# A change to a kernel

A Trainium2 kernel in raw Bass. Each change is traced through the code before it is run; then its result is given, and at the end why.

## The inputs

From the reference program:

~~~python
D_MODEL = 2048
BATCH = 1
SEQ = 512
DEPTH = 2
N_MEM = 256
Q_BLOCK = 128
RMS_EPS = 1e-6
NEG_INF = -1e30
MAX_POS_OFFSET = 1024
S5_WIDTH = 1024
S5_GROUP = 16
S5_GROUPS = S5_WIDTH // S5_GROUP
S5_STATE = 64
S5_DT_MIN = 1e-3
S5_DT_MAX = 1e-1
FOX_HEADS = 8
FOX_HEAD_DIM = 128
FOX_WIDTH = FOX_HEADS * FOX_HEAD_DIM
FOX_FORGET_BIAS = 2.0
MEM_HEADS = 4
MEM_HEAD_DIM = 128
MEM_WIDTH = MEM_HEADS * MEM_HEAD_DIM
MLA_HEADS = 8
MLA_Q_RANK = 512
MLA_KV_RANK = 512
MLA_NOPE = 128
MLA_ROPE = 64
MLA_V = 128
MLA_WIDTH = MLA_HEADS * MLA_V
ROPE_THETA = 10000.0
NSA_HEADS = 8
NSA_KV_GROUPS = 2
NSA_HEAD_DIM = 128
NSA_WIDTH = NSA_HEADS * NSA_HEAD_DIM
NSA_KV = NSA_KV_GROUPS * NSA_HEAD_DIM
NSA_CMP_LEN = 32
NSA_CMP_STRIDE = 16
NSA_CMP_HIDDEN = 256
NSA_SLC_BLOCK = 64
NSA_SLC_TOPK = 16
NSA_WINDOW = 512
FORCE_SCORE = 1e6
T5_BUCKETS = 32
T5_MAX_DIST = 1024
N_EVEN = (DEPTH + 1) // 2
N_ODD = DEPTH // 2
EVEN_IN = sum(EVEN_SPLITS)
ODD_IN = sum(ODD_SPLITS)
~~~

The reference program's inputs, by name, type and shape:

~~~text
x: float32 [1, 512, 2048]
mem: float32 [1, 256, 2048]
positions: int32 [1, 512]
norm_g: float32 [2, 2048]
mem_norm_g: float32 [2048]
final_norm_g: float32 [2048]
t5_table: float32 [32, 8]
w_out: float32 [2, 2560, 2048]
mem_w_kv: float32 [2, 2048, 1024]
even_w_in: float32 [1, 2048, 7176]
s5_lam_re: float32 [1, 64, 64]
s5_lam_im: float32 [1, 64, 64]
s5_log_dt: float32 [1, 64]
s5_b_re: float32 [1, 64, 64, 16]
s5_b_im: float32 [1, 64, 64, 16]
s5_c_re: float32 [1, 64, 16, 64]
s5_c_im: float32 [1, 64, 16, 64]
s5_d: float32 [1, 64, 16]
s5_w_glu: float32 [1, 1024, 1024]
fox_b_f: float32 [1, 8]
odd_w_in: float32 [1, 2048, 6744]
mla_g_cq: float32 [1, 512]
mla_g_ckv: float32 [1, 512]
mla_w_uq: float32 [1, 512, 1536]
mla_w_ukv: float32 [1, 512, 2048]
nsa_cmp_pe: float32 [1, 2, 32, 128]
nsa_cmp_w1: float32 [1, 2, 4096, 256]
nsa_cmp_w2: float32 [1, 2, 256, 128]
~~~

## The kernel

This version passes the check below. Parts that the changes do not touch are left out, as marked.

~~~python
import numpy as np
import math
from contextlib import ExitStack
import concourse.bass as bass
from concourse import mybir
F32 = mybir.dt.float32
F32R = mybir.dt.float32r
I32 = mybir.dt.int32
BF16 = mybir.dt.bfloat16
ACT = mybir.ActivationFunctionType
ALU = mybir.AluOpType
AX = mybir.AxisListType.X
ds = bass.ds
P = 128
D = 2048
T = 512
# ... lines 17 to 22 left out
KD = D // P
MIX = 2560
KM = MIX // P
EPS = 1e-6
NEG = -1e30
RAW = 4
COLS = 512
def const_inputs():
    half = 32
# ... lines 32 to 41 left out
def build(nc, a):
    x, mem = a["x"][0], a["mem"][0]
    out = a["out"][0]
    with ExitStack() as ctx:
        def sb(name, shape, dt=F32):
            return ctx.enter_context(nc.sbuf_tensor(name, shape, dt))
        def sem(name):
            return ctx.enter_context(nc.semaphore(name))
# ... lines 50 to 59 left out
        wraw = sb("wraw", [P, RAW, 2, COLS])
        wsp = sb("wsp", [P, RAW, 2, 2, COLS], F32R)
        A = sb("A", [P, 40, T], F32R)
        stage = sb("stage", [P, 4, COLS])
        S = sb("S", [P, 16384])
        ident = sb("ident", [P, P])
        gcol = sb("gcol", [P, 3, KD])
        small = sb("small", [P, 64])
        def s_tile(o, k=1):
            return S[:, o:o + 512 * k]
        PS = ctx.enter_context(nc.psum_tensor("PS", [P, 8, 512], F32))
        w_loaded = [sem(f"w_loaded{i}") for i in range(RAW)]
        w_hi = sem("w_hi")
        w_lo = sem("w_lo")
        slot_used = sem("slot_used")
        banks_free = sem("banks_free")
        bank_done = sem("bank_done")
        stored = sem("stored")
        ident_ok = sem("ident_ok")
        mask_ok = sem("mask_ok")
        gains_in = sem("gains_in")
        gains_pe, gains_ok = sem("gains_pe"), sem("gains_ok")
# ... lines 82 to 88 stand in the diff
        rows_ok = sem("rows_ok")
        nt_pe = sem("nt_pe")
        nt_hi = sem("nt_hi")
        nt_lo = sem("nt_lo")
        mwk = a["mem_w_kv"]
        plan = []
        count = {"slot": 0, "bank": 0, "done": 0, "stored": 0}
        last_free = [None] * 4
        def job(name, w, k_tiles, chunks, cols=COLS, nf=4, mode="F", n=T, hi=0, lo=16, to_stage=True, parts=None, turned=(), spc=None):
            spc = spc or k_tiles // 2
# ... lines 99 to 122 left out
        OUT0B = job("OUT0B", a["w_out"][0][1024:MIX, :], KM - 8, 4, mode="T", hi=8, lo=KM + 8, to_stage=False)
        w_odd = a["odd_w_in"][0]
        O1 = job("O1", w_odd, KD, 13, turned=(6,), parts=[(0, 2, 0), (2, 5, 1088), (5, 7, 1088), (7, 8, 2136), (8, 10, -3008), (10, 12, -424), (12, 13, 88)])
# ... lines 126 to 129 left out
        OUT1B = job("OUT1B", a["w_out"][1][1024:MIX, :], KM - 8, 4, mode="T", hi=8, lo=KM + 8, to_stage=False)
# ... lines 131 to 135 left out
        def sp_slot(sp, j, c, s, n, q, rounds, early, part0):
# ... lines 137 to 139 left out
            if j is E2:
                sp.dma_start(gate_raw(q), j["w"]).then_inc(w_loaded[q], 16)
                return
            if j is O2:
                sp.dma_start(wraw[:, q, :, 0:64], j["w"][:, 2 * s:2 * s + 2, 1024:1088]).then_inc(w_loaded[q], 16)
                sp.dma_start(wraw[:, q, :, 64:88], j["w"][:, 2 * s:2 * s + 2, 4672:4696]).then_inc(w_loaded[q], 16)
                return
            if j is O1 and isinstance(c, int) and c in (5, 6):
                for half in range(2):
                    sp.dma_start(wraw[:, q, :, 256 * half:256 * half + 256],
                                 j["w"][:, 2 * s:2 * s + 2, ds(3648 + 512 * half + 256 * (c - 5), 256)]).then_inc(w_loaded[q], 16)
                return
            sp.dma_start(wraw[:, q, :, 0:j["cols"]],
                         j["w"][:, 2 * s:2 * s + 2, ds(col, j["cols"])]).then_inc(w_loaded[q], 16)
        def act_slot(act, j, n, q, rounds, early):
# ... lines 155 to 160 left out
            act.wait_ge(w_loaded[q], rounds * 16 + 16 * (1 + halves))
            if not early:
                act.wait_ge(slot_used, n - 3)
            if j is E2:
                nc.scalar.activation(gate_split(q, 0), gate_raw(q), ACT.Copy).then_inc(w_hi, 1)
                return
            nc.scalar.activation(wsp[:, q, 0, :, 0:j["cols"]], wraw[:, q, :, 0:j["cols"]], ACT.Copy).then_inc(w_hi, 1)
        def dve_slot(dve, j, n, q):
            dve.wait_ge(w_hi, n + 1)
            if j is E2:
                nc.vector.tensor_tensor(gate_split(q, 1), gate_raw(q), gate_split(q, 0).bitcast(F32), ALU.subtract).then_inc(w_lo, 1)
# ... lines 172 to 178 stand in the diff
                kk, f, i = m // (3 * nf), m // 3 % nf, m % 3
                if s == j["spc"] - 1 or (s == 0 and (j is OUT0A or j is OUT1A)):
# ... lines 181 to 187 stand in the diff
                elif kk == 0 and s == 0 and i == 0 and free[f] is not None:
                    pe.wait_ge(banks_free, free[f])
                if j["name"][:3] == "mem":
                    tile, o = (24 if ap == j["lo"] else 32) + kt // 2, kt % 2 * NMEM
                else:
                    tile, o = ap + kt, 0
                if turned:
                    lhs = A[:, tile, o + f * P:o + f * P + P]
                    rhs = wsp[:, q, wp, kk, :]
                    dst = PS[:, bank + f, :]
                else:
                    lhs = wsp[:, q, wp, kk, f * P:f * P + min(P, j["cols"])]
                    rhs = A[:, tile, o:o + j["n"]]
                    dst = PS[0:min(P, j["cols"]), bank + f, 0:j["n"]]
                mm = nc.tensor.matmul(dst, lhs, rhs, start=(s == 0 and kk == 0 and i == 0),
                                      stop=(s == j["spc"] - 1 and kk == 1 and i == 2))
                if s == j["spc"] - 1 and kk == 1 and i == 2 and f < nf - 1:
                    mm.then_inc(bank_done, 1)
                if m == 6 * nf - 1:
                    mm.then_inc(slot_used, 1)
        def pe_slot(pe, j, c, s, n, q, free, bank=0):
            pe_part(pe, j, c, s, n, q, free, bank, 0, 6 * j["nf"])
        def chunk_slots(j, c):
            for s in range(j["spc"]):
                base = j["slot0"] + s
                if isinstance(c, int):
                    n = base + c * j["spc"]
                    yield s, n, n % RAW, n // RAW, n < RAW
                else:
                    assert j["spc"] % RAW == 0
                    yield s, c * j["spc"] + base, base % RAW, c * (j["spc"] // RAW) + base // RAW, False
# ... lines 219 to 221 left out
        def pe_free(j, c):
            if isinstance(c, int) and c == 0:
                free = j["first_free"]
            else:
                free = [c * j["nf"] + (j["bank0"] - j["nf"] + 1 + f) for f in range(j["nf"])] + [None] * 3
            second = not j["stage"] and c % 2 == 1
            if second or (isinstance(c, int) and c == 2 and not j["stage"]):
                free = [j["bank0"] + 4 * (c - 2) + f + 1 if c >= 2 else None for f in range(4)]
# ... lines 230 to 236 stand in the diff
            for f in range(4):
# ... lines 238 to 243 stand in the diff
                        mm = nc.tensor.matmul(PS[:, 4 + f, :], A[:, ap + 2 * s + kk, f * P:f * P + P], wsp[:, q, wp, kk, :], start=False,
                                              stop=(s == j["spc"] - 1 and m == 5))
                    if f == 3:
                        mm.then_inc(slot_used, 1)
                if f < 3:
                    mm.then_inc(bank_done, 1)
        def pe_chunk(pe, j, c, hook=None):
            free, second = pe_free(j, c)
            for s, n, q, r, early in chunk_slots(j, c):
                pe_slot(pe, j, c, s, n, q, free, 4 if second else 0)
                if hook:
                    hook(s)
        gates_half = sem("gates_half")
        def pe_forget_gates(pe):
# ... lines 258 to 260 left out
            pe.wait_ge(w_lo, n + 1)
            order = list(range(8, KD)) + list(range(8))
            for kt in order:
                first, last = kt == order[0], kt == order[-1]
                for low in ((False, True) if first else (True, False)):
                    rows, ap = (8, E2["lo"]) if low else (16, E2["hi"])
# ... lines 267 to 270 left out
            mm.then_inc(slot_used, 1)
# ... lines 272 to 278 left out
        def act_evac(act, j, c, func=ACT.Copy, scale=1.0):
            if not (isinstance(c, int) and c * 1 + j["stored0"] == 0):
                act.wait_ge(stored, c * 16 + j["stored0"] * 16)
            for f in range(j["nf"]):
# ... lines 283 to 287 left out
                rows, bank = (16, 4) if j is E2 else (min(P, j["cols"]), f)
# ... lines 289 to 298 left out
        def store_rows(j, c):
# ... lines 300 to 304 left out
            rows = lambda v: v.rearrange("(f p) t -> p f t", p=P)
# ... lines 306 to 315 left out
            if name == "UKV":
                return rows(kvD[c * COLS:(c + 1) * COLS, :])
            return {"E2": yF.rearrange("g r t -> (g r) t"), "O2": yO[6656:6744, :]}[name]
        def act_store(act, j, c):
            act.wait_ge(banks_free, c * j["nf"] + (j["bank0"] + j["nf"]))
            n = j["n"] if j["mode"] == "F" else COLS
            src = stage[:, 0:j["nf"], 0:n] if j["cols"] >= P else stage[0:16 if j is E2 else j["cols"], 0, 0:n]
# ... lines 323 to 331 stand in the diff
            if v["k"] == 0:
# ... lines 333 to 345 stand in the diff
                if c:
                    act.wait_ge(sq_done, v["sq0"] + 4 * (c - 1) + t + 1)
# ... lines 348 to 370 stand in the diff
        def dve_tiles(dve, v, ks):
            for k in ks:
# ... lines 373 to 378 stand in the diff
        def dve_split(dve, j, s):
            _, n, q, r, early = first_slots(j)[s]
# ... lines 381 to 388 stand in the diff
            act.wait_ge(sq_done, v["sq0"] + 9 + t)
# ... lines 390 to 406 stand in the diff
            if v["rows"] == 1:
                nc.vector.tensor_scalar(r1, r0, r0, var, ALU.mult, ALU.mult).then_inc(rms_step, 1)
            else:
                nc.vector.tensor_tensor(r1, r0, r0, ALU.mult).then_inc(row_square, 1)
# ... lines 411 to 463 stand in the diff
                for k in (2 * s + 4, 2 * s + 5):
                    if k < KD:
                        pe_tile(pe, v, k)
                if s < 7:
# ... lines 468 to 475 stand in the diff
            if job_ == 4 and s < 4:
                pe_tile(pe, NORMS[1], 8 + 2 * s)
                pe_tile(pe, NORMS[1], 9 + 2 * s)
            if job_ == 4 and 3 <= s < 7:
                pe.wait_ge(nt_lo, KD + 10 + 2 * (s - 3))
# ... lines 481 to 492 left out
                act_tile(act, NORMS[1], k)
        def dve_early(dve, job_, s):
            if (job_, s) == (1, 6):
                dve_var(dve, NORMS[1])
# ... lines 497 to 503 stand in the diff
        offs = [8192]
        def cut(n, *shape, at=None):
            o = offs[0] if at is None else at
            if at is None:
# ... lines 508 to 544 left out
        tC = sb("tC", [P, 512])
# ... lines 546 to 1153 left out
        SB = (0, 1, 4, 5)
# ... lines 1155 to 1158 left out
        def pe_scores(pe, t, b, x):
            u = unit(t, x)
            r = (x // t.uph) % 2
            bank = PS[:, SB[x % 4], :]
# ... lines 1163 to 1166 left out
        def dve_max(dve, t, b, x):
            u = unit(t, x)
            w, c = u["w"], x % 4
            bank = PS[:, SB[x % 4], 0:w]
# ... lines 1171 to 1173 left out
            if u["bias"]:
                nc.vector.tensor_tensor_reduce(bank, bank, u["bias"]((x // t.uph) % 2)[:, 0:w], -1.0, 3e38, ALU.add, ALU.min,
                                               accum_out=top).then_inc(t.mx, 1)
            else:
                nc.vector.tensor_reduce(top, bank, AX, ALU.max, negate=True).then_inc(t.mx, 1)
        def act_exp(act, t, b, x):
# ... lines 1180 to 1184 left out
            nc.scalar.activation(t.p[x % 4][:, 0:w], PS[:, SB[x % 4], 0:w], ACT.Exp, bias=stats[:, 4 + c:5 + c],
                                 scale=-1.0 if u["bias"] else 1.0, accum_out=stats[:, 8 + c:9 + c]).then_inc(t.ex, 1)
# ... lines 1187 to 1382 left out
        def seq_fill(pe, t, m0, m1):
            j = t.fill
            while m0 < m1:
# ... lines 1386 to 1394 left out
                m0 = m2
# ... lines 1396 to 1403 left out
        def pe_seq(pe, t):
            for x in range(t.steps):
                m0, m1, m2 = t.cut[x]
# ... lines 1407 to 1469 left out
        def seq_exp(act, t, x):
# ... lines 1471 to 1475 left out
            nc.scalar.activation(seqP[c][:, 0:w], PS[:, 4 + x % 2, 0:w], ACT.Exp, bias=stats[:, 4 + c:5 + c],
                                 scale=-1.0 if u["bias"] is not None else 1.0, accum_out=stats[:, 8 + c:9 + c]).then_inc(a_ex, 1)
# ... lines 1478 to 1500 left out
        def seq_max(dve, t, x):
            u, U = t.units[x], t.u0 + x
            w, c = u["w"], x % 4
            bank, top = PS[:, 4 + x % 2, 0:w], stats[:, 4 + c:5 + c]
# ... lines 1505 to 1535 left out
        def pool_seq(pool, t, early=0):
# ... lines 1537 to 1618 left out
        h1_out = sem("h1_out")
        thr = sb("thr", [P, 1])
        pec = sb("pec", [P, 2, 32])
        cols = sb("cols", [P, 16])
# ... lines 1623 to 1636 stand in the diff
        def pool_consts(pool):
            pool.dma_start(thr[:, :], a["c_thr"]).then_inc(const_in, 16)
            pool.dma_start(cols[:, 0:1], a["c_inv"]).then_inc(const_in, 16)
            pool.dma_start(cols[:, 1:2], a["c_sgn"]).then_inc(const_in, 16)
# ... lines 1641 to 1644 left out
            nc.gpsimd.memset(cm01[:, :], 1.0).then_inc(const_ok, 1)
            pool.wait_ge(const_ok, 2)
            nc.gpsimd.affine_select(out=cm01[:, :], in_=cm01[:, :], compare_op=ALU.is_ge, fill=0.0, base=-31,
# ... lines 1648 to 1656 stand in the diff
            for e in range(4):
                pool.dma_start(tabS[32 * e:32 * e + 32, :], a["t5_table"]).then_inc(t5_in, 16)
                pool.dma_start(tabP[32 * e + 1:32 * e + 32, :], a["t5_table"][0:31, :]).then_inc(t5_in, 16)
            nc.gpsimd.memset(mixB, 0.0).then_inc(const_ok, 1)
            for i in range(3):
                nc.gpsimd.memset(dB[i], 0.0).then_inc(const_ok, 1)
            for r in range(2):
                nc.gpsimd.memset(rowS[r], NEG).then_inc(const_ok, 1)
# ... lines 1665 to 1667 left out
            nc.gpsimd.tensor_copy(identB, ident[:, :]).then_inc(const_ok, 1)
        def dve_t5_start(dve):
# ... lines 1670 to 1672 left out
            nc.vector.tensor_copy(poskS, poskI).then_inc(t5_step, 1)
            nc.vector.tensor_tensor(dS[0], tabS, tabP, ALU.subtract).then_inc(t5_step, 1)
            dve.wait_ge(t5_step, 2)
            for e in range(4):
                h = slice(32 * e, 32 * e + 32)
                nc.vector.tensor_scalar(atS[h, :], poskS[h, e:512:4], thr[h, :], None, ALU.subtract).then_inc(t5_step, 1)
            for i in range(3):
                dve.wait_ge(t5_step, 2 if i == 0 else 6 + 8 * i)
                for e in range(4):
                    h = slice(32 * e, 32 * e + 32)
                    nc.vector.tensor_copy(dB[i][h, 8 * e:8 * e + 8], dS[i][h, :]).then_inc(t5_step, 1)
                if i < 2:
                    dve.wait_ge(t5_step, 10 + 8 * i)
                    for e in range(4):
                        h = slice(32 * e, 32 * e + 32)
                        nc.vector.tensor_tensor(dS[i + 1][h, :], dS[i][h, :], dB[i][h, 8 * e:8 * e + 8], ALU.subtract).then_inc(t5_step, 1)
# ... lines 1689 to 1697 left out
        def pe_t5(pe, n0):
            for n in (n0, n0 + 1):
                w, g = (n // 8 + 1) * P, n % 8
                bank = PS[:, 4 + n % 4, :]
# ... lines 1702 to 1707 left out
                for j_ in range(4):
                    rows = slice(32 * j_, 32 * j_ + 32)
                    mm = nc.tensor.matmul(bank[rows, w - P:w], identB[:, rows], mixB[:, 112 - 16 * g:240 - 16 * g], start=False, stop=True)
                mm.then_inc(t5_pe, 1)
        def act_t5_row(act, n):
            w = (n // 8 + 1) * P
            bank = PS[:, 4 + n % 4, :]
            act.wait_ge(t5_pe, n + 1)
            if n >= 2:
                act.wait_ge(t5_out[n % 2], 16 * (n // 2))
            nc.scalar.activation(rowS[n % 2][:, 0:w], bank[:, 0:w], ACT.Copy).then_inc(t5_row, 1)
            nc.scalar.activation(rowS[n % 2][:, w:w + w // 16 - 1], bank[:, 31:w:16], ACT.Copy).then_inc(t5_row, 1)
        def pool_t5_out(pool, n):
            i, w = n // 8, (n // 8 + 1) * P
            pool.wait_ge(t5_row, 2 * (n + 1))
            pool.dma_start(biasD[16 * (n % 8):16 * (n % 8) + 16, :, OFF[i]:OFF[i] + w + NPAD].rearrange("q h n -> (q h) n"),
                           rowS[n % 2][:, 0:w + NPAD]).then_inc(t5_out[n % 2], 16)
# ... lines 1725 to 1738 left out
        vcS = S[:, 15936:16192].rearrange("p (g d) -> p g d", g=2)
        kcS = S[:, 15872:15936].rearrange("p (g n) -> p g n", g=2)
        c_in, cmp_in, w1_in, w1_used, x_ok = sem("c_in"), sem("cmp_in"), [sem(f"w1_in{r}") for r in range(2)], sem("w1_used"), sem("x_ok")
# ... lines 1742 to 1753 stand in the diff
        def pool_w1(pool, n):
            if n >= 2:
                pool.wait_ge(w1_used, n - 1)
            r0 = (n % 4) * 1024
            pool.dma_start(w1S[n % 2], a["nsa_cmp_w1"][0][n // 4, r0:r0 + 1024, :].rearrange("(l d) h -> d l h", d=P)).then_inc(w1_in[n % 2], 16)
# ... lines 1759 to 1775 left out
        def dve_c(dve, k):
            var, r = rrS[k], sqS[k]
            n0 = 6 * k
            dve.wait_ge(ss_pe, 2)
            nc.vector.tensor_scalar(var, var, 1.0 / 512, EPS, ALU.mult, ALU.add).then_inc(rr_step, 1)
# ... lines 1781 to 1783 left out
            nc.vector.tensor_tensor(var, var, r, ALU.mult).then_inc(rr_step, 1)
# ... lines 1785 to 1902 left out
        def mla_score(i):
            def score(pe, bank, r, b, x):
# ... lines 1905 to 1909 left out
                half = slice(64 * r, 64 * r + 64)
# ... lines 1911 to 1932 left out
        def dve_rope(dve):
            dve.wait_ge(rope_in, 16)
            n = [0]
            def step(ins):
# ... lines 1937 to 1959 left out
        def pool_sum(pool, dst, e):
            half = slice(64 * e, 64 * e + 64)
# ... lines 1962 to 2051 left out
        def sp_out(sp):
            rest = slice(D // 2, D)
            for t in range(TT):
                sp.wait_ge(fin_ok, 2 * t + 2)
                sp.dma_start(out[t * P:(t + 1) * P, rest], hrows[:, t, rest]).then_inc(out_sem, 16)
# ... lines 2057 to 2059 left out
        def _(sp):
            for t in range(2):
                sp.dma_start(hrows[:, t, :], mem[t * P:(t + 1) * P, :]).then_inc(mem_in[t], 16)
# ... lines 2063 to 2073 left out
        def _(pool):
            for i, g in enumerate((a["norm_g"][0], a["norm_g"][1], a["mem_norm_g"])):
                pool.dma_start(gnat[KD * i:KD * i + KD, :], g.rearrange("(k p) -> k p", p=P)).then_inc(gains_in, 16)
            nc.gpsimd.memset(half_pi_sb[:, :], math.pi / 2).then_inc(ident_ok, 1)
            nc.gpsimd.memset(one_sb[:, :], 1.0).then_inc(ident_ok, 1)
            nc.gpsimd.memset(maskneg[:, :], 0.0).then_inc(ident_ok, 1)
            nc.gpsimd.memset(ident[:, :], 0.0).then_inc(ident_ok, 1)
            pool.wait_ge(ident_ok, 4)
            nc.gpsimd.affine_select(out=maskneg[:, :], in_=maskneg[:, :], compare_op=ALU.is_ge, fill=NEG, base=0,
# ... lines 2083 to 2089 stand in the diff
            for t in (0, 1):
                pool.dma_start(hrows[:, t, :], x[t * P:(t + 1) * P, :]).then_inc(rows_in[t], 16)
            pool.wait_ge(rows_in[1], 16)
            pool_prep_loads(pool)
# ... lines 2094 to 2155 left out
            pool.wait_ge(slot_used, OUT1A["slot0"])
# ... lines 2157 to 2161 left out
            for t in range(TT):
                pool.dma_start(hrows[:, t, :], hA[1][t * P:(t + 1) * P, :]).then_inc(rows_in[t], 16)
            pool.dma_start(gfS, a["final_norm_g"].rearrange("(a d) -> a d", a=1).broadcast_to([P, D])).then_inc(gf_in, 16)
        @block.scalar
        def _(act):
            act_sqrt_ahead(act)
# ... lines 2168 to 2178 stand in the diff
                act_tiles(act, NORMS[0], (2 * s, 2 * s + 1))
                act_early(act, 0, s)
            pend = lambda: act_evac(act, plan[0], 0)
            for n_, j in list(enumerate(plan[:4]))[1:]:
# ... lines 2183 to 2204 left out
            for c in range(4):
                act_chunk(act, OUT0B, c, lambda: None, lambda s: act_square_part(act, NORMS[2], c - 1) if c and s == 4 else None, 0 if c else 4)
            act_sqrt_ahead(act)
            act_split(act, O1, 0)
            act_split(act, O1, 1)
            act_row_square(act, NORMS[2], 0)
# ... lines 2211 to 2223 stand in the diff
                act_split(act, O1, s)
                act_tiles(act, NORMS[2], (2 * s, 2 * s + 1))
            for c in range(1, 6):
                act_chunk(act, O1, c, lambda: act_evac(act, O1, c - 1, ACT.Copy, INV_SQ if c in (3, 4) else 1.0), lambda s: act_t5_row(act, 8 * c + s - 14) if 0 <= 8 * c + s - 14 < 32 else None)
            for c in range(6, 13):
                act_chunk(act, O1, c, lambda: act_evac(act, O1, c - 1, ACT.Silu if c >= 9 else ACT.Copy, INV_SQ if c == 8 else 1.0), lambda s: act_late(act, c, s))
            act_chunk(act, O2, 0, lambda: act_evac(act, O1, 12, ACT.Silu))
# ... lines 2231 to 2248 left out
        def _(pe):
            pe.wait_ge(ident_ok, 6)
            pe.wait_ge(gains_in, 48)
            nc.tensor.transpose(PS[:, 0, 0:3 * KD], gnat, ident[0:3 * KD, 0:3 * KD]).then_inc(gains_pe, 1)
# ... lines 2253 to 2255 left out
            pe.wait_ge(nt_lo, KD + 8)
# ... lines 2257 to 2265 left out
            pe_chunk(pe, GLU, 0, lambda s: pe.wait_ge(zlo_ok, 2 * s + 4) if s < 3 else None)
            pe_chunk(pe, GLU, 1)
            pe.wait_ge(banks_free, GLU["bank0"] + 4)
            pe.wait_ge(mask_ok, 2)
            pe_seq(pe, SEQ0)
# ... lines 2271 to 2278 stand in the diff
                pe_chunk(pe, O1, c, lambda s: pe_late(pe, c, s))
            pe_chunk(pe, O2, 0)
            pe.wait_ge(cn_ok, 2)
            pe_chunk(pe, UQ, 0, lambda s: pe.wait_ge(cn_ok, 4) if s == 0 else None)
            for c in range(1, 3):
                pe_chunk(pe, UQ, c)
# ... lines 2285 to 2288 left out
            pe.wait_ge(banks_free, OUT1A["bank0"])
# ... lines 2290 to 2293 left out
            pe_chunk_of_heads(pe, OUT1B, MLA.done)
            for c in range(1, 3):
                pe_chunk(pe, OUT1B, c)
            pe_rows_last(pe, OUT1B, 3, 4)
        @block.vector
        def _(dve):
# ... lines 2300 to 2313 stand in the diff
                dve_split(dve, plan[0], s)
                dve_tiles(dve, NORMS[0], (2 * s, 2 * s + 1))
                dve_early(dve, 0, s)
            for n_, j in list(enumerate(plan[:4]))[1:]:
# ... lines 2318 to 2343 left out
            for c in range(4):
                dve_chunk(dve, OUT0B, c, lambda s: dve_out(dve, OUT0B, c - 1, 16) if c and s == 2 else None, 0 if c else 4)
            dve_split(dve, O1, 0)
            dve_split(dve, O1, 1)
# ... lines 2348 to 2362 stand in the diff
                dve_split(dve, O1, s)
                dve_tiles(dve, NORMS[2], (2 * s, 2 * s + 1))
                if s == 5:
                    dve_t5_start(dve)
            for c in range(1, 5):
                dve_chunk(dve, O1, c, lambda s: dve_t5_ind(dve, 8 * (c - 1) + s))
# ... lines 2369 to 2407 left out
~~~

## The check

Each version is built for the chip and then run in the instruction-level simulator with its race detector on. The run must end, and the outputs must be finite and agree with the reference within bounds. A version can fail by a data race, a semaphore race, a deadlock, NaN or inf, wrong values, a read of memory that it has not written, or a refusal by the build. The simulator fills memory that was never written with NaN and refuses most reads of bytes that still belong to an earlier tile.

## Change 1, to the kernel above

~~~diff
--- before.py
+++ after.py
@@ -82,7 +82,10 @@
         gnat = S[0:3 * KD, 16256:16384]
         rows_in = [sem(f"rows_in{t}") for t in range(4)]
         mem_in = [sem(f"mem_in{t}") for t in range(2)]
-        rows_act = sem("rows_act")
+        diag_ok = sem("diag_ok")
+        sq_act, sq_dve = sem("sq_act"), sem("sq_dve")
+        first_hi, first_lo = sem("first_hi"), sem("first_lo")
+        half_pe, half_hi, half_lo = sem("half_pe"), sem("half_hi"), sem("half_lo")
         sq_done = sem("sq_done")
         rms_step = sem("rms_step")
         rms_sqrt = sem("rms_sqrt")
@@ -172,7 +175,7 @@
                 return
             nc.vector.tensor_tensor(wsp[:, q, 1, :, 0:j["cols"]], wraw[:, q, :, 0:j["cols"]],
                                     wsp[:, q, 0, :, 0:j["cols"]].bitcast(F32), ALU.subtract).then_inc(w_lo, 1)
-        def pe_part(pe, j, c, s, n, q, free, bank, m0, m1):
+        def pe_part(pe, j, c, s, n, q, free, bank, m0, m1, waits=True):
             turned = j["mode"] == "T" or (isinstance(c, int) and c in j["turned"])
             nf = j["nf"]
             for m in range(m0, m1):
@@ -181,7 +184,7 @@
                     kk, f = m // 3 % 2, m // 6
                 kt = 2 * s + kk
                 wp, ap = ((0, j["hi"]), (0, j["lo"]), (1, j["hi"]))[i]
-                if m == 0:
+                if m == 0 and waits:
                     pe.wait_ge(w_lo, n + 1)
                 if j is OUT0A and c == 0:
                     pass
@@ -230,7 +233,7 @@
             if j is GLU and c == 1:
                 free[0] = E2["bank0"] + 1
             return free, second
-        def pe_rows_last(pe, j, c, held):
+        def pe_rows_last(pe, j, c, held, midway=None):
             slots = list(chunk_slots(j, c))
             for s, n, q, r, early in slots[:-held]:
                 pe_slot(pe, j, c, s, n, q, pe_free(j, c)[0], 4)
@@ -238,6 +241,8 @@
                 for s, n, q, r, early in slots[-held:]:
                     if f == 0:
                         pe.wait_ge(w_lo, n + 1)
+                    if f == 3 and s == j["spc"] - 1 and midway:
+                        midway()
                     for m in range(6):
                         kk, i = m // 3, m % 3
                         wp, ap = ((0, j["hi"]), (0, j["lo"]), (1, j["hi"]))[i]
@@ -323,9 +328,8 @@
             act.dma_start(store_rows(j, c), src).then_inc(stored, 16)
         hrows = S[:, 0:8192].rearrange("p (t d) -> p t d", t=4)
         junk = PS[:, 4:8, :]
-        NORMS = [dict(tiles=2, g=2, k=0), dict(tiles=4, g=0, k=1), dict(tiles=4, g=1, k=2, out=OUT0B, sq0=6, step0=10, root0=2, row0=0, rows=2),
-                 dict(tiles=4, k=3, out=OUT1B, sq0=22, step0=18, root0=4, row0=2, rows=1)]
-        scaled = S[:, 8192:16384].rearrange("p (t d) -> p t d", t=4)
+        NORMS = [dict(tiles=2, g=2, k=0), dict(tiles=4, g=0, k=1), dict(tiles=4, g=1, k=2, out=OUT0B, sq0=4, step0=8, root0=2, row0=0, rows=2),
+                 dict(tiles=4, k=3, out=OUT1B, sq0=20, step0=14, root0=4, row0=2, rows=1)]
         sqp = sb("sqp", [P, 4, 4])
         spare = sb("spare", [P, 1])
         def normed(v, k, low):
@@ -333,13 +337,24 @@
                 return A[:, (24 if low else 32) + k // 2, k % 2 * NMEM:k % 2 * NMEM + NMEM]
             return A[:, (16 if low else 0) + k, :]
         def act_square(act, v, i):
-            t = (i + 2) % 4 if v["k"] == 1 else i
-            act.wait_ge(*((mem_in[t], 16) if v["k"] == 0 else (rows_in[t], 16)))
+            if v["k"] == 0:
+                act.wait_ge(mem_in[i], 16)
+                if i:
+                    act.wait_ge(sq_act, i)
+                nc.scalar.activation(junk[:, 0:2, :], hrows[:, i, 0:D // 2], ACT.Square, accum_out=small[:, i:i + 1]).then_inc(sq_act, 1)
+                return
+            t = (i + 2) % 4
+            act.wait_ge(rows_in[t], 16)
             if i:
-                act.wait_ge(sq_done, [0, 2][v["k"]] + i)
-            elif v["k"] == 1:
+                act.wait_ge(sq_done, i)
+            else:
                 act.wait_ge(nt_lo, KD)
             nc.scalar.activation(junk, hrows[:, t, :], ACT.Square, accum_out=small[:, t:t + 1]).then_inc(sq_done, 1)
+        def dve_square(dve, t):
+            dve.wait_ge(mem_in[t], 16)
+            half = hrows[:, t, D // 2:D]
+            nc.vector.tensor_tensor_reduce(S[:, 14336 + 1024 * t:15360 + 1024 * t] if t == 0 else S[:, 12288:13312], half, half, -4.0 / D, -4.0 * EPS,
+                                           ALU.mult, ALU.add, accum_out=small[:, 2 + t:3 + t]).then_inc(sq_dve, 1)
         def act_square_part(act, v, c):
             for t in range(4):
                 act.wait_ge(banks_free, v["out"]["bank0"] + 4 * c + t + 1)
@@ -348,23 +363,23 @@
                 nc.scalar.activation(s_tile(14336 + 512 * t), hrows[:, t, c * COLS:(c + 1) * COLS], ACT.Square,
                                      accum_out=sqp[:, t, c:c + 1]).then_inc(sq_done, 1)
         def act_root(act, v):
-            act.wait_ge(rms_step, 5 * v["k"] + 1)
-            nc.scalar.activation(small[:, 8:8 + v["tiles"]], small[:, 4:4 + v["tiles"]], ACT.Sqrt).then_inc(rms_sqrt, 1)
+            act.wait_ge(rms_step, 4 * v["k"] + 1)
+            nc.scalar.activation(small[:, 8:8 + v["tiles"]], small[:, 4:4 + v["tiles"]], ACT.Sqrt, scale=-1.0).then_inc(rms_sqrt, 1)
         def act_tile(act, v, k):
             if k == 0 and v["k"] == 0:
                 act.wait_ge(gains_ok, 1)
-            act.wait_ge(nt_pe, KD * v["k"] + k + 1)
+            act.wait_ge(nt_pe, norm_index(v, k) + 1)
             nc.scalar.activation(normed(v, k, False), PS[:, 4 + k % 4, 0:v["tiles"] * P], ACT.Copy,
                                  scale=gcol[:, v["g"], k:k + 1]).then_inc(nt_hi, 1)
-        PIECES = (slice(0, 512), slice(512, D))
-        def act_scale(act, v, i, piece):
-            act.wait_ge(rows_ok, ROWS0[v["k"]] + 1)
-            cs = PIECES[piece]
-            nc.scalar.activation((scaled if v["k"] == 2 else hrows)[:, i, cs], hrows[:, i, cs], ACT.Copy, scale=small[:, 20 + i:21 + i]).then_inc(rows_act, 1)
         def act_sqrt_ahead(act):
             act.wait_ge(ident_ok, 4)
             nc.scalar.activation(spare[:, 0:1], one_sb[:, 0:1], ACT.Sqrt)
-        ROWS0 = [0, 3, 8]
+        def diag(t):
+            return tC[:, t * P:t * P + P]
+        def dve_diag(dve, t):
+            nc.vector.tensor_scalar(diag(t), ident[:, :], small[:, 20 + t:21 + t], None, ALU.mult).then_inc(diag_ok, 1)
+        def norm_index(v, k):
+            return KD * v["k"] + k - (4 if v["k"] == 2 else 0)
         def act_tiles(act, v, ks):
             for k in ks:
                 act_tile(act, v, k)
@@ -373,6 +388,16 @@
                 dve_tile(dve, v, k)
         def first_slots(j):
             return list(chunk_slots(j, 0))
+        def act_first(act):
+            j, (_, n, q, r, early) = plan[0], first_slots(plan[0])[0]
+            act.wait_ge(w_loaded[q], 16)
+            for kk in range(2):
+                nc.scalar.activation(wsp[:, q, 0, kk, :], wraw[:, q, kk, :], ACT.Copy).then_inc(*((first_hi, 1) if kk == 0 else (w_hi, 1)))
+        def dve_first(dve, kk):
+            _, n, q, r, early = first_slots(plan[0])[0]
+            dve.wait_ge(*((first_hi, 1) if kk == 0 else (w_hi, n + 1)))
+            nc.vector.tensor_tensor(wsp[:, q, 1, kk, :], wraw[:, q, kk, :], wsp[:, q, 0, kk, :].bitcast(F32),
+                                    ALU.subtract).then_inc(*((first_lo, 1) if kk == 0 else (w_lo, 1)))
         def act_split(act, j, s):
             _, n, q, r, early = first_slots(j)[s]
             act_slot(act, j, n, q, r, early)
@@ -381,8 +406,13 @@
             dve_slot(dve, j, n, q)
         def dve_var(dve, v):
             t = v["tiles"]
-            dve.wait_ge(sq_done, [2, 6][v["k"]])
-            nc.vector.tensor_scalar(small[:, 4:4 + t], small[:, 0:t], 1.0 / D, EPS, ALU.mult, ALU.add).then_inc(rms_step, 1)
+            if v["k"] == 0:
+                dve.wait_ge(sq_act, 2)
+                dve.wait_ge(sq_dve, 2)
+                nc.vector.scalar_tensor_tensor(small[:, 4:6], small[:, 0:2], -4.0 / D, small[:, 2:4], ALU.mult, ALU.add).then_inc(rms_step, 1)
+                return
+            dve.wait_ge(sq_done, 4)
+            nc.vector.tensor_scalar(small[:, 4:4 + t], small[:, 0:t], -4.0 / D, -4.0 * EPS, ALU.mult, ALU.add).then_inc(rms_step, 1)
         row_sum, row_root, row_square = sem("row_sum"), sem("row_root"), sem("row_square")
         def act_row_square(act, v, t):
             act.wait_ge(banks_free, v["out"]["bank0"] + 13 + t)
@@ -390,17 +420,17 @@
             nc.scalar.activation(s_tile(14336 + 512 * t), hrows[:, t, 3 * COLS:D], ACT.Square, accum_out=sqp[:, t, 3:4]).then_inc(sq_done, 1)
         def act_row_root(act, v, i):
             t0, t1 = v["rows"] * i, v["rows"] * (i + 1)
-            act.wait_ge(rms_step, v["step0"] + 4 * i + 1)
-            nc.scalar.activation(small[:, 8 + t0:8 + t1], small[:, 4 + t0:4 + t1], ACT.Sqrt).then_inc(rms_sqrt, 1)
+            act.wait_ge(rms_step, v["step0"] + 3 * i + 1)
+            nc.scalar.activation(small[:, 8 + t0:8 + t1], small[:, 4 + t0:4 + t1], ACT.Sqrt, scale=-1.0).then_inc(rms_sqrt, 1)
             act.wait_ge(row_root, v["row0"] + i + 1)
         def dve_row_root(dve, v, i):
-            step = v["step0"] + 4 * i
+            step = v["step0"] + 3 * i
             t0, t1 = v["rows"] * i, v["rows"] * (i + 1)
             dve.wait_ge(sq_done, v["sq0"] + 12 + t1)
             ssq, var, root, r0, r1, r = (small[:, 4 * k + t0:4 * k + t1] for k in range(6))
             nc.vector.tensor_reduce(ssq, sqp[:, t0:t1, :], AX, ALU.add).then_inc(row_sum, 1)
             dve.wait_ge(row_sum, v["row0"] + i + 1)
-            nc.vector.tensor_scalar(var, ssq, 1.0 / D, EPS, ALU.mult, ALU.add).then_inc(rms_step, 1)
+            nc.vector.tensor_scalar(var, ssq, -4.0 / D, -4.0 * EPS, ALU.mult, ALU.add).then_inc(rms_step, 1)
             dve.wait_ge(rms_sqrt, v["root0"] + i + 1)
             nc.vector.reciprocal(r0, root).then_inc(rms_step, 1)
             dve.wait_ge(rms_step, step + 2)
@@ -411,53 +441,36 @@
                 dve.wait_ge(row_square, i + 1)
                 nc.vector.tensor_tensor(r1, r1, var, ALU.mult).then_inc(rms_step, 1)
             dve.wait_ge(rms_step, step + 3)
-            nc.vector.tensor_scalar(r1, r1, -0.5, 1.5, ALU.mult, ALU.add).then_inc(rms_step, 1)
-            dve.wait_ge(rms_step, step + 4)
-            nc.vector.tensor_tensor(r, r0, r1, ALU.mult).then_inc(row_root, 1)
+            nc.vector.scalar_tensor_tensor(r, r1, 3.0, r0, ALU.add, ALU.mult).then_inc(row_root, 1)
             dve.wait_ge(row_root, v["row0"] + i + 1)
-        def scale_part(t, cs):
-            return scaled[:, t, cs], hrows[:, t, cs], small[:, 20 + t:21 + t]
-        def act_part(act, t, c0, c1):
-            o, i, r = scale_part(t, slice(c0, c1))
-            nc.scalar.activation(o, i, ACT.Copy, scale=r).then_inc(rows_act, 1)
-        def dve_part(dve, t, c0, c1):
-            o, i, r = scale_part(t, slice(c0, c1))
-            nc.vector.tensor_scalar(o, i, r, None, ALU.mult).then_inc(rows_ok, 1)
         def dve_rms(dve, v):
             t = v["tiles"]
             ssq, var, root, r0, r1, r = (small[:, 4 * i:4 * i + t] for i in range(6))
             dve.wait_ge(rms_sqrt, v["k"] + 1)
             nc.vector.reciprocal(r0, root).then_inc(rms_step, 1)
-            dve.wait_ge(rms_step, 5 * v["k"] + 2)
+            dve.wait_ge(rms_step, 4 * v["k"] + 2)
             nc.vector.tensor_tensor(r1, r0, r0, ALU.mult).then_inc(rms_step, 1)
-            dve.wait_ge(rms_step, 5 * v["k"] + 3)
+            dve.wait_ge(rms_step, 4 * v["k"] + 3)
             nc.vector.tensor_tensor(r1, r1, var, ALU.mult).then_inc(rms_step, 1)
-            dve.wait_ge(rms_step, 5 * v["k"] + 4)
-            nc.vector.tensor_scalar(r1, r1, -0.5, 1.5, ALU.mult, ALU.add).then_inc(rms_step, 1)
-            dve.wait_ge(rms_step, 5 * v["k"] + 5)
-            nc.vector.tensor_tensor(r, r0, r1, ALU.mult).then_inc(rows_ok, 1)
-            dve.wait_ge(rows_ok, ROWS0[v["k"]] + 1)
-        def dve_scale(dve, v, i, cs=slice(0, D)):
-            nc.vector.tensor_scalar((scaled if v["k"] == 2 else hrows)[:, i, cs], hrows[:, i, cs], small[:, 20 + i:21 + i], None, ALU.mult).then_inc(rows_ok, 1)
+            dve.wait_ge(rms_step, 4 * v["k"] + 4)
+            nc.vector.scalar_tensor_tensor(r, r1, 3.0, r0, ALU.add, ALU.mult).then_inc(rows_ok, 1)
+            dve.wait_ge(rows_ok, v["k"] + 1)
         def dve_tile(dve, v, k):
             if k == 0 and v["k"] == 0:
                 dve.wait_ge(gains_ok, 1)
             if k == 8 and v["k"] == 1:
                 dve.wait_ge(slot_used, E0["slot0"])
-            dve.wait_ge(nt_hi, KD * v["k"] + k + 1)
+            dve.wait_ge(nt_hi, norm_index(v, k) + 1)
             nc.vector.scalar_tensor_tensor(normed(v, k, True), PS[:, 4 + k % 4, 0:v["tiles"] * P], gcol[:, v["g"], k:k + 1],
                                            normed(v, k, False).bitcast(F32), ALU.mult, ALU.subtract).then_inc(nt_lo, 1)
         def pe_tile(pe, v, k):
-            if k == 0 or (k == 4 and v["k"] != 1):
-                pe.wait_ge(rows_ok, {(0, 0): 2, (0, 4): 3, (1, 0): 8, (2, 0): 11, (2, 4): 13}[v["k"], k])
-            if (v["k"], k) in ((0, 0), (0, 4), (2, 0), (2, 8)):
-                pe.wait_ge(rows_act, {(0, 0): 1, (0, 4): 2, (2, 0): 4, (2, 8): 7}[v["k"], k])
-            g = KD * v["k"] + k
-            if g >= 4:
+            if k == 0:
+                pe.wait_ge(diag_ok, (2, 6)[v["k"]])
+            g = norm_index(v, k)
+            if g >= 4 and not (v["k"] == 2 and k < 8):
                 pe.wait_ge(nt_lo, g - 3)
-            rows = scaled if v["k"] == 2 else hrows
             for t in range(v["tiles"]):
-                mm = nc.tensor.transpose(PS[:, 4 + k % 4, t * P:(t + 1) * P], rows[:, t, k * P:(k + 1) * P], ident[:, :])
+                mm = nc.tensor.matmul(PS[:, 4 + k % 4, t * P:(t + 1) * P], hrows[:, t, k * P:(k + 1) * P], diag(t), start=True, stop=True)
             mm.then_inc(nt_pe, 1)
         def pe_norm(pe, v, j):
             def following(s):
@@ -468,8 +481,73 @@
                     pe.wait_ge(nt_lo, KD * v["k"] + 2 * s + 4)
             for k in range(4):
                 pe_tile(pe, v, k)
-            pe.wait_ge(nt_lo, KD * v["k"] + 2)
-            pe_chunk(pe, j, 0, following)
+            pe.wait_ge(nt_lo, KD * v["k"] + 1)
+            for s, n, q, r, early in chunk_slots(j, 0):
+                if s == 0:
+                    pe.wait_ge(first_lo, 1)
+                    pe_part(pe, j, 0, s, n, q, pe_free(j, 0)[0], 0, 0, 12, waits=False)
+                    pe.wait_ge(nt_lo, KD * v["k"] + 2)
+                    pe.wait_ge(w_lo, n + 1)
+                    pe_part(pe, j, 0, s, n, q, pe_free(j, 0)[0], 0, 12, 24)
+                else:
+                    pe_slot(pe, j, 0, s, n, q, pe_free(j, 0)[0])
+                following(s)
+        def half_bank(h, k):
+            o = 256 * (k % 2)
+            return 4 + 2 * h + k // 2, slice(o, o + 256)
+        def pe_half_tiles(pe, h):
+            pe.wait_ge(diag_ok, 8 + 2 * h)
+            for k in range(4):
+                bank, cs = half_bank(h, k)
+                for t in (2 * h, 2 * h + 1):
+                    o = cs.start + t % 2 * P
+                    mm = nc.tensor.matmul(PS[:, bank, o:o + P], hrows[:, t, k * P:(k + 1) * P], diag(t), start=True, stop=True)
+                mm.then_inc(half_pe, 1)
+        def act_half_tile(act, v, h, k):
+            bank, cs = half_bank(h, k)
+            act.wait_ge(half_pe, 4 * h + k + 1)
+            nc.scalar.activation(normed(v, k, False)[:, 256 * h:256 * h + 256], PS[:, bank, cs], ACT.Copy, scale=gcol[:, v["g"], k:k + 1]).then_inc(half_hi, 1)
+        def dve_half_tile(dve, v, h, k):
+            bank, cs = half_bank(h, k)
+            cols_ = slice(256 * h, 256 * h + 256)
+            dve.wait_ge(half_hi, 4 * h + k + 1)
+            nc.vector.scalar_tensor_tensor(normed(v, k, True)[:, cols_], PS[:, bank, cs], gcol[:, v["g"], k:k + 1],
+                                           normed(v, k, False)[:, cols_].bitcast(F32), ALU.mult, ALU.subtract).then_inc(half_lo, 1)
+        def pe_half_slot(pe, j, s, h, kk):
+            _, n, q, r, early = first_slots(j)[s]
+            pe.wait_ge(w_lo, n + 1)
+            pe.wait_ge(half_lo, 4 * h + 2 * s + kk + 1)
+            free = pe_free(j, 0)[0]
+            for f in range(4):
+                for i in range(3):
+                    if s == 0 and kk == 0 and i == 0 and h == 0:
+                        pe.wait_ge(banks_free, free[f])
+                    wp, ap = ((0, j["hi"]), (0, j["lo"]), (1, j["hi"]))[i]
+                    mm = nc.tensor.matmul(PS[:, f, 256 * h:256 * h + 256], wsp[:, q, wp, kk, f * P:f * P + P],
+                                          A[:, ap + 2 * s + kk, 256 * h:256 * h + 256], start=(s == 0 and kk == 0 and i == 0 and h == 0), stop=False)
+            if h == 1 and kk == 1:
+                mm.then_inc(slot_used, 1)
+        def pe_norm_halves(pe, v, j):
+            def tiles(k0):
+                for k in (k0, k0 + 1):
+                    if k < KD:
+                        pe_tile(pe, v, k)
+            for kk in range(2):
+                pe_half_slot(pe, j, 0, 0, kk)
+            pe_half_slot(pe, j, 1, 0, 0)
+            pe_half_tiles(pe, 1)
+            pe_half_slot(pe, j, 1, 0, 1)
+            for kk in range(2):
+                pe_half_slot(pe, j, 0, 1, kk)
+            pe.wait_ge(half_lo, 8)
+            tiles(4)
+            for kk in range(2):
+                pe_half_slot(pe, j, 1, 1, kk)
+            tiles(6)
+            for s, n, q, r, early in first_slots(j)[2:]:
+                pe.wait_ge(nt_lo, KD * v["k"] + 2 * s - 2)
+                pe_slot(pe, j, 0, s, n, q, pe_free(j, 0)[0])
+                tiles(2 * s + 4)
         def pe_early(pe, job_, s):
             if 4 <= 8 * (job_ - 2) + s < 12:
                 pe_tile(pe, NORMS[1], 8 * (job_ - 2) + s - 4)
@@ -497,7 +575,7 @@
             if (job_, s) == (1, 7):
                 dve_rms(dve, NORMS[1])
             if job_ == 2 and s < 4:
-                dve_scale(dve, NORMS[1], s)
+                dve_diag(dve, s)
             for k in early_tiles(job_, s):
                 dve_tile(dve, NORMS[1], k)
         ctx.enter_context(nc.allow_non_contiguous_dma(reason="small columns of gains"))
@@ -1623,14 +1701,15 @@
         ones = sb("ones", [P, P])
         const_in, const_ok = sem("const_in"), sem("const_ok")
         OFF = [0, 160, 448, 864]
-        poskS, poskI = S[:, 0:512], S[:, 512:1024].bitcast(I32)
-        tabS, tabP = S[:, 1024:1032], S[:, 1032:1040]
-        atS = S[:, 1040:1168]
-        dS = [S[:, 1168 + 8 * i:1176 + 8 * i] for i in range(3)]
-        dB = [S[:, 1200 + 16 * i:1216 + 16 * i].bitcast(BF16) for i in range(3)]
-        identB, mixB = S[:, 1248:1312].bitcast(BF16), S[:, 1312:1432].bitcast(BF16)
-        indS = [[S[:, 1536 + 1024 * r + 256 * j:1792 + 1024 * r + 256 * j].bitcast(BF16) for j in range(4)] for r in range(4)]
-        rowS = [S[:, 5632 + 544 * r:6176 + 544 * r] for r in range(2)]
+        T5 = 8192
+        poskS, poskI = S[:, T5:T5 + 512], S[:, T5 + 512:T5 + 1024].bitcast(I32)
+        tabS, tabP = S[:, T5 + 1024:T5 + 1032], S[:, T5 + 1032:T5 + 1040]
+        atS = S[:, T5 + 1040:T5 + 1168]
+        dS = [S[:, T5 + 1168 + 8 * i:T5 + 1176 + 8 * i] for i in range(3)]
+        dB = [S[:, T5 + 1200 + 16 * i:T5 + 1216 + 16 * i].bitcast(BF16) for i in range(3)]
+        identB, mixB = S[:, T5 + 1248:T5 + 1312].bitcast(BF16), S[:, T5 + 1312:T5 + 1432].bitcast(BF16)
+        indS = [[S[:, T5 + 1536 + 1024 * r + 256 * j:T5 + 1792 + 1024 * r + 256 * j].bitcast(BF16) for j in range(4)] for r in range(4)]
+        rowS = [S[:, T5 + 5632 + 544 * r:T5 + 6176 + 544 * r] for r in range(2)]
         t5_in, t5_step, t5_ind, t5_pe, t5_row = [sem(n) for n in ("t5_in", "t5_step", "t5_ind", "t5_pe", "t5_row")]
         t5_out = [sem(f"t5_out{r}") for r in range(2)]
         cm01 = sb("cm01", [P, 1])
@@ -1648,9 +1727,7 @@
                                     pattern=[[0, 1]], channel_multiplier=1).then_inc(const_ok, 1)
             pool.wait_ge(const_ok, 3)
         def pool_t5_loads(pool):
-            pool.wait_ge(h1_out, 16)
-            pool.wait_ge(rows_ok, ROWS0[2] + 5)
-            pool.wait_ge(rows_act, 7)
+            pool.wait_ge(sq_done, NORMS[2]["sq0"] + 16)
             pool.dma_start(poskI, a["positions"].broadcast_to([P, T])).then_inc(t5_in, 16)
             nc.gpsimd.memset(tabP, 0.0).then_inc(const_ok, 1)
             pool.wait_ge(const_ok, 4)
@@ -1742,12 +1819,14 @@
         sq_ok, ss_pe, rr_step, rr_root, cn_step, cn_ok = [sem(n) for n in ("sq_ok", "ss_pe", "rr_step", "rr_root", "cn_step", "cn_ok")]
         cmp_g, w2_in, cmp2_pe, cmp2_ok, cmp_out = [sem(n) for n in ("cmp_g", "w2_in", "cmp2_pe", "cmp2_ok", "cmp_out")]
         def pool_c(pool):
+            for r in range(2):
+                pool.wait_ge(t5_out[r], 16 * 16)
             pool.wait_ge(stored, 16 * (O1["stored0"] + 2))
             for k in range(2):
                 pool.dma_start(cS[:, 4 * k:4 * k + 4, :], yO[512 * k:512 * k + 512, :].rearrange("(f p) t -> p f t", p=P)).then_inc(c_in, 16)
         def pool_cmp(pool):
-            for r in range(2):
-                pool.wait_ge(t5_out[r], 16 * 16)
+            pool.wait_ge(h1_out, 16)
+            pool.wait_ge(nt_pe, 3 * KD - 4)
             pool.wait_ge(stored, 16 * (O1["stored0"] + 5))
             for k in range(2):
                 pool.dma_start(rawS[k], yO[2048 + 256 * k:2304 + 256 * k, :].rearrange("(g p) t -> p g t", p=P)).then_inc(cmp_in, 16)
@@ -2083,7 +2162,7 @@
                                     pattern=[[-1, P]], channel_multiplier=1).then_inc(ident_ok, 1)
             nc.gpsimd.affine_select(out=ident[:, :], in_=ident[:, :], compare_op=ALU.not_equal, fill=1.0, base=0,
                                     pattern=[[-1, P]], channel_multiplier=1).then_inc(ident_ok, 1)
-            pool.wait_ge(sq_done, 2)
+            pool.wait_ge(sq_act, 2)
             for t in (2, 3):
                 pool.dma_start(hrows[:, t, :], x[t * P:(t + 1) * P, :]).then_inc(rows_in[t], 16)
             pool.wait_ge(nt_pe, KD)
@@ -2168,11 +2247,9 @@
             act_square(act, NORMS[0], 0)
             act_square(act, NORMS[0], 1)
             act_root(act, NORMS[0])
-            act_split(act, plan[0], 0)
-            act_scale(act, NORMS[0], 1, 0)
+            act_first(act)
             act_tiles(act, NORMS[0], (0, 1))
             act_split(act, plan[0], 1)
-            act_scale(act, NORMS[0], 1, 1)
             act_tiles(act, NORMS[0], (2, 3))
             for s in range(2, 8):
                 act_split(act, plan[0], s)
@@ -2211,13 +2288,12 @@
             act_row_square(act, NORMS[2], 1)
             act_row_root(act, NORMS[2], 0)
             act_row_square(act, NORMS[2], 2)
-            act_part(act, 0, 1024, D)
+            for k in range(4):
+                act_half_tile(act, NORMS[2], 0, k)
             act_row_square(act, NORMS[2], 3)
             act_row_root(act, NORMS[2], 1)
-            act_part(act, 2, 0, 512)
-            act_tiles(act, NORMS[2], range(4))
-            for t in range(1, 4):
-                act_part(act, t, 1024, D)
+            for k in range(4):
+                act_half_tile(act, NORMS[2], 1, k)
             act_split(act, O1, 2)
             act_tiles(act, NORMS[2], (4, 5))
             for s in range(3, 8):
@@ -2271,8 +2347,8 @@
             pe_chunk_of_heads(pe, OUT0B, 2)
             for c in range(1, 3):
                 pe_chunk(pe, OUT0B, c)
-            pe_rows_last(pe, OUT0B, 3, 2)
-            pe_norm(pe, NORMS[2], O1)
+            pe_rows_last(pe, OUT0B, 3, 2, lambda: pe_half_tiles(pe, 0))
+            pe_norm_halves(pe, NORMS[2], O1)
             for c in range(1, 5):
                 pe_chunk(pe, O1, c, lambda s: pe_t5(pe, 8 * (c - 1) + s - 1) if s % 2 else None)
             for c in range(5, 13):
@@ -2300,14 +2376,18 @@
             dve.wait_ge(ident_ok, 6)
             nc.vector.tensor_copy(identR[:, :], ident[:, :]).then_inc(mask_ok, 1)
             nc.vector.tensor_copy(masknegR[:, :], maskneg[:, :]).then_inc(mask_ok, 1)
+            dve_square(dve, 0)
+            dve_square(dve, 1)
             dve.wait_ge(gains_pe, 1)
             nc.vector.tensor_copy(gcol[:, :, :], PS[:, 0, 0:3 * KD].rearrange("p (i k) -> p i k", i=3)).then_inc(gains_ok, 1)
             dve_var(dve, NORMS[0])
             dve_rms(dve, NORMS[0])
-            dve_scale(dve, NORMS[0], 0, PIECES[0])
-            dve_split(dve, plan[0], 0)
-            dve_tiles(dve, NORMS[0], (0, 1))
-            dve_scale(dve, NORMS[0], 0, PIECES[1])
+            dve_diag(dve, 0)
+            dve_diag(dve, 1)
+            dve_first(dve, 0)
+            dve_tiles(dve, NORMS[0], (0,))
+            dve_first(dve, 1)
+            dve_tiles(dve, NORMS[0], (1,))
             dve_split(dve, plan[0], 1)
             dve_tiles(dve, NORMS[0], (2, 3))
             for s in range(2, 8):
@@ -2348,15 +2428,19 @@
             dve_out_row(dve, OUT0B, 3, 16, 0)
             dve_out_row(dve, OUT0B, 3, 16, 1)
             dve_row_root(dve, NORMS[2], 0)
+            dve_diag(dve, 0)
+            dve_diag(dve, 1)
             dve_out_row(dve, OUT0B, 3, 16, 2)
-            dve_part(dve, 0, 0, 1024)
+            for k in range(2):
+                dve_half_tile(dve, NORMS[2], 0, k)
             dve_out_row(dve, OUT0B, 3, 16, 3)
-            dve_part(dve, 1, 0, 1024)
+            for k in range(2, 4):
+                dve_half_tile(dve, NORMS[2], 0, k)
             dve_row_root(dve, NORMS[2], 1)
-            dve_part(dve, 3, 0, 512)
-            dve_tiles(dve, NORMS[2], range(4))
-            dve_part(dve, 2, 512, 1024)
-            dve_part(dve, 3, 512, 1024)
+            dve_diag(dve, 2)
+            dve_diag(dve, 3)
+            for k in range(4):
+                dve_half_tile(dve, NORMS[2], 1, k)
             dve_split(dve, O1, 2)
             dve_tiles(dve, NORMS[2], (4, 5))
             for s in range(3, 8):
~~~

### Trace

1. Hunks in order.
   - Semaphores: `rows_act` goes; `diag_ok`, `sq_act`, `sq_dve`, `first_*`, `half_*` come.
   - `pe_part` gains `waits`; `pe_rows_last` gains `midway`, before the last slot of f=3.
   - `NORMS`: sq0 4 and 20, step0 8 and 14; `scaled` goes.
   - Memory squares are split between ACT (PSUM banks 4,5) and DVE (S 14336:15360 and 12288:13312).
   - RMS is recast with -4/D and one step fewer.
   - Row scaling becomes a matmul by `diag(t)` in `tC`.
   - Slot 0 of `plan[0]` is split by kk.
   - Half tiles for NORMS[2] use banks 4..7; half slots use banks 0..3.
   - T5 buffers move up by 8192. Waits in `pool_t5_loads`, `pool_c` and `pool_cmp` move.
   - ACT, PE and DVE sequences follow.

2. Are the RMS values right? Memory: DVE leaves -4/D·half -4·EPS, and `dve_var` adds -4/D times the ACT half, giving -4v. Sqrt with `scale=-1.0` gives 2√v, so r0 = 1/(2√v). Then r1 = r0²·(-4v), near -1, and (r1+3)·r0 is near 1/√v. This is r0(3-4v·r0²), the former Newton step. The argument order of `tensor_tensor_reduce` matches `dve_max`: scale, then initial value, then ops. Values close.

3. Step counts. `dve_var` plus three increments in `dve_rms` makes 4 each, 8 after two norms, equal to step0=8. `dve_row_root` increments `rms_step` three times: var, reciprocal, r1·var (or the fused form for rows=1). Two trips reach 14, the next step0. ACT waits 9, 12, then 15, 18 and so on. `sq_done` is 4 after NORMS[1], 20 after NORMS[2]. Counts agree.

4. Is `diag_ok` consistent? NORMS[0] gives 2, NORMS[1] 6, then 8 and 10. `pe_tile` waits 2 and 6; `pe_half_tiles` waits 8 and 10. Rewriting `tC` follows DVE tile 15, which needed the PE tile complete through `nt_pe` and `nt_hi`. Other users of `tC` stand in omitted lines, so nothing is inferred about them. The product has `hrows` as the stationary [token, d] and the diagonal as moving, giving [d, token] scaled. Both operands are SBUF fp32 and the output is fp32 PSUM.

5. First slot. `first_lo` 1 and `nt_lo` 1 release m=0..11, which is kk=0 for all four f. `nt_lo` 2 and `w_lo` n+1 release m=12..23, and m=23 increments `slot_used`. DVE does first 0, tile 0, first 1, tile 1, while ACT issues both pieces before its tiles. Nothing waits in a cycle. Banks 4,5 used as junk are protected because `dve_var` waits `sq_act` 2 before the diagonals.

6. `norm_index` for NORMS[2]: tile 4 is 32, tile 15 is 43, so the final count is 44 = `3 * KD - 4`. `pe_slot` s=2 waits 34, meaning tiles 4 and 5; s=7 waits 44. Tile 8 has g=36 and waits 33, meaning tile 4 left bank 4. Tiles 4 and 5 follow `half_lo` 8. This reuse closes.

7. Do half slots accumulate properly? For s=0, kk=0, h=0 each bank f gets `start=True`. The Trainium skill's PSUM page says this clears the whole bank's bits, so h=1, written first with `start=False`, overwrites columns 256:512. Later kk and s add. No second start occurs in the bank. Values are sound.

8. Can `midway` deadlock? PE waits `diag_ok` 8 before the last six matmuls of f=3. DVE reaches the diagonals after rows 0 and 1 and the root. Those need `bank_done` of f=0,1 (already issued) and ACT squares 0 and 1. Row 2 needs f=2, also issued. DVE then takes half tiles 0 and 1, which ACT supplies after square 2; row 3 comes later. No cycle appears.

9. Are banks 4 and 5 free at midway? `half_bank(0, k)` gives 4,4,5,5. OUT0B rows 0 and 1 were read by DVE before the diagonals. Banks 6 and 7 come after `diag_ok` 10, itself after rows 2 and 3. The old data are ordered away.

10. Are accesses ordered inside a half-tile bank? k=0 takes columns 0:256 of bank 4, and k=1 takes 256:512 of the same bank. `mm.then_inc(half_pe, 1)` fires per k, and PE goes on to k=1 with no wait. ACT needs only `act.wait_ge(half_pe, 4 * h + k + 1)`: for h=1, k=0 that is 5, while PE may be writing columns 256:512 of bank 6. The bytes are disjoint, but the Trainium skill's PSUM page says two engines on one bank and quadrant at once collide, disjoint columns included. All 128 partitions are touched, so quadrants do not separate them.

11. Could another wait close that? At h=0 ACT is held by `act_row_square(act, NORMS[2], 2)`, which waits for DVE row 2; this delays it but names no later `half_pe` value. At h=1 ACT has only `row_root` 2 before it, which precedes the diagonals, so it can be waiting when the first tile completes. PE's k=1 matmuls are next in its queue. Nothing orders them.

12. The readers conflict too. ACT k=0 increments `half_hi`, DVE then reads bank 4 columns 0:256, and ACT goes on to bank 4 columns 256:512 once `half_pe` is 2. No `half_lo` wait stands on ACT. The same PSUM page counts a ScalarE read against a VectorE read as a collision. In the old tiles, `4 + k % 4` placed consecutive tiles in different banks, which kept both pairs apart.

13. T5 moves to S 8192..14911. ACT square scratch from 14336 is closed by `sq_done` 20, the last row square. `hrows` now stays live until `pool_cmp` waits `nt_pe` 44 and `h1_out`. `pool_c` now waits `t5_out` 256, which is 16 DMAs per r for 32 rows. It would hang if the pool issued `pool_c` before the last `pool_t5_out`, or if PE stopped in O1 chunk 5 for its result. The pool sequence and `pe_late` are left out, so that is undecided.

14. Weighing. Arithmetic, counts, slot splitting and accumulation close. The printed fault is the shared half-tile bank: PE write against ACT read, and ACT read against DVE read, with no ordering wait. It is met at the first half tiles, before the moved pool waits matter. A checker that compares bytes alone would let it through, which is the main route to a pass. The forecast is a PSUM bank conflict, held with moderate confidence.

Verdict before the run: it fails with a data race (chance of passing: 42 in 100).

### Result

The version failed with a data race.

~~~text
PsumBankConflict: PSUM bank conflict (core 0): Activation READ(PS) and the earlier PE WRITE(PS) both use PSUM bank 4, partitions 0-31, and nothing orders them: the earlier instruction is PE instruction #5327 and engine Activation is only synchronized with PE instructions through #5325.
Prior Instruction I-11173 :  PE Matmult out=[dt.float32@PS_set+2432:[[4096, 128], [1, 128]]] in=[dt.float32@tC_set+128:[[512, 128], [1, 128]], dt.float32@S_set+2176:[[16384, 128], [1, 128]]] start_tensor_calc=True stop_tensor_calc=True tile_size=(128, 128) tile_position=(0, 0)  update:S[half_pe]++1
Current Instruction I-3485 : ACT Activation wait:S[half_pe]>=1 out=[dt.float32r@A_set:[[20480, 128], [1, 256]]] in=[dt.float32@PS_set+2048:[[4096, 128], [1, 256]], 0, dt.float32@gcol_set+16:[[48, 128], [1, 1]], 0] func=ActivationFunctionType.Copy  update:S[half_hi]++1
~~~

## Trying a fix

Steps 10 to 12 found it: ACT, after `half_pe` 1 (#5325), reads bank 4 from 2048 while PE #5327 writes tile 1 at 2432. A repair must make ACT await both writes, and DVE both ACT reads; only banks 4 and 5 are free at `midway`.

~~~diff
--- before.py
+++ after.py
@@ -506,10 +506,10 @@
         def act_half_tile(act, v, h, k):
             bank, cs = half_bank(h, k)
-            act.wait_ge(half_pe, 4 * h + k + 1)
+            act.wait_ge(half_pe, 4 * h + k // 2 * 2 + 2)
             nc.scalar.activation(normed(v, k, False)[:, 256 * h:256 * h + 256], PS[:, bank, cs], ACT.Copy, scale=gcol[:, v["g"], k:k + 1]).then_inc(half_hi, 1)
         def dve_half_tile(dve, v, h, k):
             bank, cs = half_bank(h, k)
             cols_ = slice(256 * h, 256 * h + 256)
-            dve.wait_ge(half_hi, 4 * h + k + 1)
+            dve.wait_ge(half_hi, 4 * h + k // 2 * 2 + 2)
             nc.vector.scalar_tensor_tensor(normed(v, k, True)[:, cols_], PS[:, bank, cs], gcol[:, v["g"], k:k + 1],
                                            normed(v, k, False)[:, cols_].bitcast(F32), ALU.mult, ALU.subtract).then_inc(half_lo, 1)
~~~

Each bank now passes whole from PE to ACT to DVE, with thresholds 2, 4, 6 and 8. PE issues all four tiles of a half without waiting for ACT, and ACT reads a pair without waiting for DVE, so no cycle arises. `half_lo` 8 still precedes tiles 4 to 7. The risk is a later fault not yet reached: the moved T5 buffers, the pool waits or a left-out use of `tC`. A pass is likelier than not. Chance of passing: 77 in 100.

The patched version passed the check.

The pass confirms that the two waits order each shared bank's accesses; the patched version was not run on a chip. They cure the fault and give up overlaps inside one bank. No run tested the `half_hi` wait alone. The cause's "only banks 4 and 5 are free" goes too far: banks 0 to 3 are likely drained too (`dve_out` is left out), but the half slots take them next. Its "must" goes too far as well: the tiles of a half could instead alternate between its two banks, with PE waiting for `half_lo` before it writes a bank again. That form was not run.

## Why change 1 failed

The deciding rule is in the message and in the Trainium skill's PSUM page: accesses of two engines must be ordered by bank and quadrant, not by address. Before the change, `nt_pe` rose after the last write of the one tile in its bank. On a chip, a TensorE write and a ScalarE read that overlap there raise `PSUM_COLLISION`, and the reader mostly gets wrong data (not run).

The trace in hindsight. The forecast was right. Step 10 decided it, with step 11 closing the escape routes.

Step 10's worked case was h=1, bank 6, while the message names half 0. Step 11 had kept h=0 open, because the `act_row_square` wait "names no later `half_pe` value".

Step 12's second fault, ACT read against DVE read, was shown by no run. The patched version closes it: its `half_hi` waits are 2 and 4 for half 0, 6 and 8 for half 1.

Step 13 left the `pool_c` order undecided on left-out lines. The patched version does not alter that order, so the simulator pass settles the doubt there. Step 14's thought of a checker that compares bytes alone is answered by the message.

To carry over. When a change packs two tiles into one PSUM bank on the same quadrants, check that any two accesses to it by different engines are ordered, reads against reads included, even where their columns are disjoint. A wait that covers only the consumer's own tile does not order its read against the producer's write of the other tile.
